# A change to a kernel

A Trainium2 kernel in raw Bass. Each change is traced through the code before it is run; then its result is given, and at the end why.

## The inputs

From the reference program:

~~~python
D_MODEL = 1024
BATCH = 1
SEQ = 512
DEPTH = 1
MEM_LEN = 256
MLA_HEADS = 8
MLA_NOPE_DIM = 64
MLA_ROPE_DIM = 32
MLA_V_DIM = 64
MLA_Q_LORA = 384
MLA_KV_LORA = 256
FOX_HEADS = 8
FOX_HEAD_DIM = 64
MEM_HEADS = 4
MEM_HEAD_DIM = 128
N_BRANCHES = 3
D_FF = 2816
BLOCK_Q = 128
ROPE_THETA = 10000.0
LN_EPS = 1e-5
RMS_EPS = 1e-6
DEEPNORM_ALPHA = (2.0 * DEPTH) ** 0.25
DEEPNORM_BETA = (8.0 * DEPTH) ** -0.25
MLA_W = MLA_HEADS * MLA_V_DIM
FOX_W = FOX_HEADS * FOX_HEAD_DIM
MEM_W = MEM_HEADS * MEM_HEAD_DIM
IN_COLS = MLA_Q_LORA + MLA_KV_LORA + MLA_ROPE_DIM + 3 * FOX_W + FOX_HEADS + MEM_W + N_BRANCHES * D_MODEL
kernel_name = "hybrid_mla_fox_memxattn_macaron_deepnorm"
_drawn_inputs = setup_inputs
def setup_inputs(seed: int = 0) -> dict:
    key = jax.random.key(seed)
    ks = jax.random.split(key, 32)
    L = DEPTH
    def nrm(k, shape, scale):
        return jax.random.normal(k, shape, jnp.float32) * scale
    x = nrm(ks[0], (BATCH, SEQ, D_MODEL), 1.0)
    mem = nrm(ks[1], (BATCH, MEM_LEN, D_MODEL), 1.0)
    start = jax.random.randint(ks[2], (BATCH, 1), 0, 1024, dtype=jnp.int32)
    positions = (start + jnp.arange(SEQ, dtype=jnp.int32)[None, :]).astype(jnp.int32)
    return {
        "x": x,
        "mem": mem,
        "positions": positions,
        "ln1_g": 1.0 + nrm(ks[3], (L, D_MODEL), 0.02),
        "ln1_b": nrm(ks[4], (L, D_MODEL), 0.02),
        "ffn1_w_in": nrm(ks[5], (L, D_MODEL, 2 * D_FF), D_MODEL ** -0.5),
        "ffn1_w_down": nrm(ks[6], (L, D_FF, D_MODEL), D_FF ** -0.5 * DEEPNORM_BETA),
        "w_in": nrm(ks[7], (L, D_MODEL, IN_COLS), D_MODEL ** -0.5),
        "b_gate": nrm(ks[8], (L, N_BRANCHES * D_MODEL), 0.01),
        "mla_q_norm": 1.0 + nrm(ks[9], (L, MLA_Q_LORA), 0.02),
        "mla_w_uq": nrm(ks[10], (L, MLA_Q_LORA, MLA_HEADS * (MLA_NOPE_DIM + MLA_ROPE_DIM)), MLA_Q_LORA ** -0.5),
        "mla_kv_norm": 1.0 + nrm(ks[11], (L, MLA_KV_LORA), 0.02),
        "mla_w_ukv": nrm(ks[12], (L, MLA_KV_LORA, MLA_HEADS * (MLA_NOPE_DIM + MLA_V_DIM)), MLA_KV_LORA ** -0.5),
        "fox_b_f": 2.0 + nrm(ks[13], (L, FOX_HEADS), 0.5),
        "mem_w_kv": nrm(ks[14], (L, D_MODEL, 2 * MEM_W), D_MODEL ** -0.5),
        "w_br_mla": nrm(ks[15], (L, MLA_W, D_MODEL), MLA_W ** -0.5),
        "w_br_fox": nrm(ks[16], (L, FOX_W, D_MODEL), FOX_W ** -0.5),
        "w_br_mem": nrm(ks[17], (L, MEM_W, D_MODEL), MEM_W ** -0.5),
        "w_out": nrm(ks[18], (L, D_MODEL, D_MODEL), D_MODEL ** -0.5 * DEEPNORM_BETA),
        "ln2_g": 1.0 + nrm(ks[19], (L, D_MODEL), 0.02),
        "ln2_b": nrm(ks[20], (L, D_MODEL), 0.02),
        "ffn2_w_in": nrm(ks[21], (L, D_MODEL, 2 * D_FF), D_MODEL ** -0.5),
        "ffn2_w_down": nrm(ks[22], (L, D_FF, D_MODEL), D_FF ** -0.5 * DEEPNORM_BETA),
        "ln3_g": 1.0 + nrm(ks[23], (L, D_MODEL), 0.02),
        "ln3_b": nrm(ks[24], (L, D_MODEL), 0.02),
    }
def setup_inputs(seed=0):
    import zlib
    import numpy as np
    out = dict(_drawn_inputs(seed))
    spreads = {}
    factors = {'ln1_g': 2.942,
     'b_gate': 34.779,
     'mla_q_norm': 8.0,
     'mla_kv_norm': 8.0,
     'fox_b_f': 3.046,
     'ln2_g': 2.806,
     'ln2_b': 2.919,
     'ln3_g': 8.443,
     'ln3_b': 8.278}
    for name, (base, spread) in spreads.items():
        noise = np.random.default_rng([zlib.crc32(name.encode()), seed]).standard_normal(out[name].shape)
        drawn = base * np.exp(spread * noise) if base else spread * noise
        out[name] = __import__('jax').numpy.asarray(drawn.astype(out[name].dtype))
    for name, factor in factors.items():
        out[name] = (out[name] * factor).astype(out[name].dtype)
    return out
~~~

## The kernel

This version passes the check below. Parts that the changes do not touch are left out, as marked.

~~~python
from contextlib import ExitStack
import numpy as np
import concourse.bass as bass
from concourse import mybir
F32 = mybir.dt.float32
F32R = mybir.dt.float32r
I32 = mybir.dt.int32
ALU = mybir.AluOpType
ACT = mybir.ActivationFunctionType
AX = mybir.AxisListType
P = 128
S, D, M = 512, 1024, 256
KD = D // P
NT = S // P
FF = 2816
NF = FF // P
HEADS, MEM_HEADS = 8, 4
NOPE, ROPE, DV = 64, 32, 64
QK_MLA = NOPE + ROPE
QL, KVL = 384, 256
KQ, KKV = QL // P, KVL // P
FOX_W = 512
ALPHA = 2.0 ** 0.25
# ... lines 24 to 33 left out
RING = 4
# ... lines 35 to 37 left out
B_MV = B_MK + 4
B_C = B_MV + 4
B_KF = B_C + KQ + KKV
# ... lines 41 to 46 left out
B_MG = B_FV2 + 2
# ... lines 48 to 50 left out
B_END = B_DN2 + NF
E_MK, E_MV, E_C, E_KF, E_MQ, E_FQK, E_UQ, E_K, E_V, E_FV, E_ALL = 0, 4, 6, 11, 13, 17, 25, 33, 41, 45, 49
J_MEM, J_MLA, J_FOX, J_END = 0, 4, 12, 20
# ... lines 54 to 56 left out
def shape_constants():
    c = np.zeros((P, 8), np.float32)
    half = ROPE // 2
# ... lines 60 to 68 left out
def layer_program(nc, x, mem, positions, ln1_g, ln1_b, ffn1_w_in, ffn1_w_down, w_in, b_gate,
                  mla_q_norm, mla_w_uq, mla_kv_norm, mla_w_ukv, fox_b_f, mem_w_kv, w_br_mla, w_br_fox,
                  w_br_mem, w_out, ln2_g, ln2_b, ffn2_w_in, ffn2_w_down, ln3_g, ln3_b, consts, out):
    with ExitStack() as ctx:
# ... lines 73 to 87 left out
        X = at("X", [P, NT, D], F32, 80 * K1)
        merged = at("merged", [P, KD, S], F32, 80 * K1)
        A = 96 * K1
# ... lines 91 to 93 left out
        Q = at("Q", [P, HEADS, S], F32, A)
        craw = at("craw", [P, KQ + KKV, S], F32, A)
# ... lines 96 to 98 left out
        cqhi = at("cqhi", [P, KQ, S], F32R, A + 20 * K1)
        cqlo = at("cqlo", [P, KQ, S], F32R, A + 26 * K1)
        V = at("V", [P, NT, 512], F32, A + 32 * K1)
        mv = at("mv", [P, 2, 512], F32, A + 32 * K1)
        rms = at("rms", [P, 2, S], F32, A + 36 * K1)
# ... lines 104 to 107 left out
        ckhi = at("ckhi", [P, KKV, S], F32R, A + 56 * K1)
        cklo = at("cklo", [P, KKV, S], F32R, A + 60 * K1)
# ... lines 110 to 116 left out
        T = PB + 5 * K1
        pthi = at("pthi", [P, 1024], F32R, T)
        ptlo = at("ptlo", [P, 1024], F32R, T + 4 * K1)
        res = at("res", [P, 2, D], F32, T)
        tabs = at("tabs", [P, 5, S], F32, 80 * K1)
        rtmp = at("rtmp", [P, S], F32, 90 * K1)
        G = T + 8 * K1
# ... lines 124 to 128 left out
        lng = at("lng", [P, D], F32, G)
        lnb = at("lnb", [P, D], F32, G + 4 * K1)
# ... lines 131 to 139 left out
        SM = Z + 3584
# ... lines 141 to 143 left out
        gq, bf = rms_gain[:, 0:KQ + KKV], rms_gain[:, 5:6]
        moments = at("moments", [P, 16], F32, SM + 160)
        stats = moments[:, 0:12].rearrange("p (a b) -> p a b", b=6)
        mvar, rstd = moments[:, 12:14], moments[:, 14:16]
# ... lines 148 to 151 left out
        ps = ctx.enter_context(nc.psum_tensor("ps", [P, 8, 512], F32))
        spill = nc.dram_tensor("spill_x1", (S, D), F32, kind="Internal").ap()
        def sem(name):
            return ctx.enter_context(nc.semaphore(name))
        w_raw = [sem(f"w_raw{i}") for i in range(RING)]
        w_hi, w_lo = sem("w_hi"), sem("w_lo")
        w_used = sem("w_used")
# ... lines 159 to 163 left out
        sp_out = sem("sp_out")
        f_rows = sem("f_rows")
        y_out = sem("y_out")
        pool_c = sem("pool_c")
        act_c = sem("act_c")
        t_done = sem("t_done")
        t_hi, t_lo = sem("t_hi"), sem("t_lo")
# ... lines 171 to 176 stand in the diff
        pj = sem("pj")
        sq_done, ss_done = sem("sq_done"), sem("ss_done")
        rm_sd, rm_r = sem("rm_sd"), sem("rm_r")
        cn, cn_hi, cn_lo = sem("cn"), sem("cn_hi"), sem("cn_lo")
        tb_v, tb_s = sem("tb_v"), sem("tb_s")
        fg_v, fg_s = sem("fg_v"), sem("fg_s")
        rp = sem("rp")
# ... lines 184 to 196 left out
        def wait(eng, s, v):
            if not isinstance(v, int) or v > 0:
                eng.wait_ge(s, v)
        def apart(eng, *held):
            if any(not isinstance(v, int) for v in held):
# ... lines 202 to 223 left out
        def before(br, i, p):
# ... lines 225 to 229 left out
            n, like, _ = block(B_MG + 16 * br + 2 * p - 2, i)
# ... lines 231 to 238 left out
        def _(sp):
            def load(b, src):
                n, like, lap = b
                apart(sp, n)
                wait(sp, w_lo, n - RING + 1)
# ... lines 244 to 246 left out
                sp.dma_start(dst, src).then_inc(w_raw[like % RING], 16)
# ... lines 248 to 269 left out
            sp.dma_start(cst[:], consts).then_inc(c_in, 16)
            first = up(B_UP1, ffn1_w_in)
            for t in range(2):
                sp.dma_start(X[:, t, :], xv[t]).then_inc(x_in[t], 16)
            load(block(B_UP1), kcols(ffn1_w_in, 0))
            for t in range(2, NT):
                sp.dma_start(X[:, t, :], xv[t]).then_inc(x_in[t], 16)
# ... lines 277 to 279 left out
            sp.dma_start(res[:, :, :], memv).then_inc(m_in, 16)
            with nc.allow_non_contiguous_dma(reason="small per-feature parameters"):
                sp.dma_start(bg[:], b_gate.rearrange("(c p) -> p c", p=P)).then_inc(k_in, 16)
                sp.dma_start(gq[:, 0:KQ], mla_q_norm.rearrange("(c p) -> p c", p=P)).then_inc(k_in, 16)
                sp.dma_start(gq[:, KQ:KQ + KKV], mla_kv_norm.rearrange("(c p) -> p c", p=P)).then_inc(k_in, 16)
                sp.dma_start(bf[0:HEADS, :], fox_b_f.rearrange("(p a) -> p a", a=1)).then_inc(k_in, 16)
            sp.dma_start(pos[64:96, :], positions.partition_broadcast(ROPE)).then_inc(k_in, 16)
# ... lines 287 to 299 left out
            for t in range(NT):
                wait(sp, lnc, 6 * (t + 1))
                sp.dma_start(spill[t * P:(t + 1) * P, :], X[:, t, :]).then_inc(sp_out, 16)
# ... lines 303 to 306 left out
            n, like, lap = block(B_KF)
            wait(sp, w_lo, n - RING + 1)
            kfv = raw[:, n % RING, :].rearrange("p (k m) -> p k m", m=P)
            sp.dma_start(kfv[:, :, 64:96], kcols(w_in, C_KPE, ROPE)).then_inc(w_raw[n % RING], 16)
            with nc.allow_non_contiguous_dma(reason="eight columns"):
                sp.dma_start(kfv[:, :, 96:104], kcols(w_in, C_FLOG, HEADS)).then_inc(kf_in, 16)
# ... lines 313 to 325 left out
            wait(sp, fg_v, 7)
            wait(sp, rp, 12)
            for r0, s0 in ((64, 1), (65, 2), (66, 0), (67, 0), (96, 0), (97, 0), (98, 3), (99, 4)):
                sp.dma_start(Kt[r0:r0 + 1, :, :], tabs[0:HEADS, s0, :]).then_inc(f_rows, 16)
            for b, (w_br, gate) in enumerate(((w_br_mem, 2), (w_br_mla, 0), (w_br_fox, 1))):
# ... lines 331 to 335 left out
            wait(sp, ms_lo, KD)
            wait(sp, sp_out, 16 * NT)
            for t in range(NT):
                sp.dma_start(X[:, t, :], spill[t * P:(t + 1) * P, :]).then_inc(x_in[t], 16)
# ... lines 340 to 345 left out
            wait(sp, lnc, 6 * 2 * NT)
            ln_params(ln3_g, ln3_b)
            with sp.Fori(2, NF // 2) as i:
                second(i)
            dn2 = down(B_DN2, ffn2_w_down)
            with sp.Fori(0, NF // 4) as i:
# ... lines 352 to 361 stand in the diff
            nc.gpsimd.memset(maskF[:], 0.0).then_inc(pool_c, 1)
            nc.gpsimd.memset(ones[:], 1.0).then_inc(pool_c, 1)
            pool.wait_ge(pool_c, 3)
            nc.gpsimd.affine_select(out=ident[:], in_=ident[:], compare_op=ALU.not_equal, fill=1.0, base=0,
                                    pattern=[[-1, P]], channel_multiplier=1).then_inc(pool_c, 1)
            nc.gpsimd.affine_select(out=maskF[:], in_=maskF[:], compare_op=ALU.is_ge, fill=NEG, base=0,
                                    pattern=[[-1, P]], channel_multiplier=1).then_inc(pool_c, 1)
            def low(b):
                n, like, lap = b
                v = wcols(like)
                pool.wait_ge(w_hi, n + 1)
                nc.gpsimd.tensor_tensor(v(wlo), v(raw), v(whi).bitcast(F32), ALU.subtract).then_inc(w_lo, 1)
# ... lines 374 to 381 left out
                for j in range(RING):
                    low(block(B_MG + 3 + j, i))
            for n in range(B_MG + 47, B_OUT + 3):
                low(block(n))
            with pool.Fori(0, (B_END - B_OUT - 3) // RING) as i:
                for j in range(RING):
# ... lines 388 to 393 stand in the diff
                n, like, lap = b
                v = wcols(like)
                act.wait_ge(w_raw[like % RING], lap * 16 + 16)
                if like == B_KF:
                    act.wait_ge(kf_in, 16)
                wait(act, w_used, n - RING + 1)
# ... lines 400 to 405 left out
            def sd(q):
                act.wait_ge(lnc, 6 * q + 3)
                nc.scalar.activation(rstd[:, q % 2:q % 2 + 1], mvar[:, 1:2], ACT.Sqrt,
                                     bias=cst[:, 2:3]).then_inc(ln_sd, 1)
            def up(b0, h0):
                def body(i):
                    for p in range(2):
                        na, la, _ = block(b0 + 2 * p, i)
                        f = i * 2 + p
                        act.wait_ge(w_used, na + 1)
                        wait(act, h_done, f + h0 - 1)
# ... lines 417 to 420 left out
            def hidden_hi(f, slot, h0, after=None):
                apart(act, f)
                act.wait_ge(h_done, f + h0 + 1)
                if after is not None:
                    act.wait_ge(w_used, after)
                nc.scalar.activation(hhi[:, slot, :], row(h, f), ACT.Copy).then_inc(hs_hi, 1)
            def ffn(b0, b1, h0, start):
# ... lines 428 to 433 left out
                with act.Fori(0, 4) as i:
                    for j in range(RING):
                        n, _, _ = block(b1 + j, i)
# ... lines 437 to 441 left out
            def evac(dst, src, done_sem, done, **kw):
                act.wait_ge(done_sem, done)
                nc.scalar.activation(dst, src, ACT.Identity if kw else ACT.Copy, **kw).then_inc(ev, 1)
# ... lines 445 to 539 left out
            def head(kind, J, hd, pair, p, more, nxt, a, b, after=lambda qt: None):
                j = J(0)
                src = v_source(kind, hd)
                apart(act, j)
                wait(act, pv_done, j)
                nc.scalar.activation(v_parts(kind)[0], src, ACT.Copy).then_inc(sv_hi, 1)
                def probs_hi(kb):
                    w = S if kind == "mem" else S - P * kb
                    off = PT_OFF[kind != "mem"][kb]
                    act.wait_ge(pt_done, pt_first(j) + kb + 1)
                    nc.scalar.activation(pthi[:, off:off + w], ps[:, 2 + kb % 2, 0:w],
                                         ACT.Copy).then_inc(ph_done, 1)
                probs_hi(0)
                probs_hi(1)
                after(-1)
                for qt in range(NT):
                    if qt >= 2 and kind != "mem":
                        probs_hi(qt)
                    if more:
                        exponentials(kind, J(1), 1 - p, qt)
                    after(qt)
                if nxt is not None:
                    stage(*nxt)
                a()
                apart(act, j)
                act.wait_ge(pv_done, j + 1)
                if kind == "mem":
                    nc.scalar.activation(MQ[:, hd, :], ps[:, 4 + p, :], ACT.Copy).then_inc(o_done, 1)
                else:
                    t = Q if kind == "mla" else FQK
                    nc.scalar.activation(rows(t, 64 * p, 64 * p + 64, pair), ps[64:128, 4 + p, :],
                                         ACT.Copy).then_inc(oc_done, 1)
                b()
            memory_query(0)
            stage("mem", 0, 0, 0, 0)
            for c, width in enumerate((QL, KVL)):
                act.wait_ge(ss_done, c + 1)
                nc.scalar.activation(rms[:, c, :], ps[:, 2 + c, :], ACT.Sqrt, scale=1.0 / width,
                                     bias=cst[:, 3:4]).then_inc(rm_sd, 1)
# ... lines 579 to 586 left out
            for hd in range(MEM_HEADS):
                n = B_FQK + 2 * hd
                def fill_a():
                    evac(FQK[:, 2 * hd, :], ps[:, 6, :], w_used, n + 1)
                    high(block(n + 4))
                def fill_b():
                    evac(FQK[:, 2 * hd + 1, :], ps[:, 7, :], w_used, n + 2)
                    high(block(n + 5))
                    if hd in (1, 2):
                        for c in (range(KQ) if hd == 1 else range(KQ, KQ + KKV)):
                            act.wait_ge(cn, c + 1)
                            dst = cqhi[:, c, :] if c < KQ else ckhi[:, c - KQ, :]
                            nc.scalar.activation(dst, craw[:, c, :], ACT.Copy).then_inc(cn_hi, 1)
                nxt = ("mem", hd + 2, hd + 2, 0, hd % 2) if hd + 2 < MEM_HEADS else None
                head("mem", lambda d: hd + d, hd, None, hd % 2, hd + 1 < MEM_HEADS, nxt, fill_a, fill_b)
            def split_hi(src, br, c):
                act.wait_ge(o_done, (MEM_HEADS, J_FOX, J_END)[br])
                if br:
                    act.wait_ge(w_used, B_MG + 16 * br)
                nc.scalar.activation(ohi[:, c, :], src[:, c, :], ACT.Copy).then_inc(os_hi, 1)
            for hd in range(HEADS):
                evac(Q[0:QK_MLA, hd, :], ps[0:QK_MLA, hd % 4, :],
                     *((pj, hd + 1) if hd < 7 else (w_used, B_UQ + KQ)))
            for n in range(B_UQ, B_UQ + KQ):
                high(block(n + 4))
            nc.scalar.activation(kh[64:96, :], kf[64:96, :], ACT.Copy).then_inc(kr, 1)
            for n in (B_FV, B_FV + 1):
                high(block(n + 4))
            for c in range(4):
                split_hi(MQ, 0, c)
            for hd in range(HEADS):
                evac(Kt[0:NOPE, hd, :], ps[0:NOPE, hd % 4, :], pj, HEADS + hd)
            for t in range(NT):
                evac(V[:, t, :], ps[:, t, :], *((pj, 2 * HEADS + t) if t < 3 else (w_used, B_UKV + KKV)))
            act.wait_ge(rp, 12)
            act.wait_ge(ev, E_V + NT)
            stage("mla", J_MLA, 0, 0, 0)
            for n in (B_UKV, B_UKV + 1, B_FV2):
                high(block(n + 4))
# ... lines 626 to 633 stand in the diff
                apart(act, g)
                act.wait_ge(w_used, n + 1)
                wait(act, mg_done, g)
                bank = 6
                bcol = (2, 0, 1)[br] * 8
                b_ap = bg[:, bcol + d:bcol + d + 1] if isinstance(d, int) else bg[:, bass.ds(d + bcol, 1)]
                nc.scalar.activation(sig[:], ps[:, bank, :], ACT.Tanh, scale=0.5, bias=b_ap).then_inc(sg_done, 1)
            def branch_heads(kind, br, j0):
                def body(i, last=False):
                    for p in range(2):
                        hd = i * 2 + p
                        prev = before(br, i, p)
                        def after(qt):
                            if prev is not None and qt == -1:
                                n, _, b, d, g = prev
# ... lines 649 to 660 stand in the diff
                            nxt = ("fox", J_FOX + p, p, 0, p) if kind == "mla" else None
                        head(kind, lambda d: i * 2 + (j0 + p + d), hd, i, p, kind == "mla" or not (last and p == 1),
                             nxt, a, lambda: None, after)
                body(0)
# ... lines 665 to 671 stand in the diff
            gate(b, n, d, g)
            high(block(n + 4))
            for c in range(4):
                split_hi(FQK, 2, c)
            high(block(n + 5))
            def merge(i):
                for p in range(2):
                    n, _, _ = block(B_MG + 32 + 2 * p, i)
# ... lines 680 to 702 left out
            with act.Fori(0, 4) as i:
                for j in range(RING):
                    n, _, _ = block(B_DN2 + j, i)
# ... lines 706 to 713 left out
        def _(dve):
            def turned_lo(g, t):
                dve.wait_ge(t_hi, g + 1)
                nc.vector.tensor_tensor(xlo[:, :, t * P:(t + 1) * P],
                                        ps[:, 2 * t:2 * t + 2, :].rearrange("p a (k m) -> p (a k) m", m=P),
                                        xhi[:, :, t * P:(t + 1) * P].bitcast(F32), ALU.subtract).then_inc(t_lo, 1)
            def norm(q):
                t = q % NT
                r = res[:, q % 2, :]
                yv = ps[:, 2 * t:2 * t + 2, :].rearrange("p a n -> p (a n)")
                if t < NT - 1:
                    dve.wait_ge(y_done, (NT - 1) * (q // NT) + t + 1)
                else:
                    dve.wait_ge(w_used, (B_MK, B_UP2, B_END)[q // NT])
# ... lines 728 to 733 stand in the diff
                nc.vector.bn_stats(stats[:, 1, :], r[:, 512:1024]).then_inc(lnc, 1)
                dve.wait_ge(lnc, 6 * q + 2)
# ... lines 736 to 741 stand in the diff
                                               ALU.add).then_inc(lnc, 1)
            def up(b0, h0):
                def body(i):
                    for p in range(2):
                        nb, _, _ = block(b0 + 2 * p + 1, i)
                        f = i * 2 + p
                        dve.wait_ge(sl_done, f + h0 + 1)
                        dve.wait_ge(w_used, nb + 1)
                        nc.vector.scalar_tensor_tensor(row(h, f), stmp[:, p, :], 0.5, ps[:, 2 * p + 1, :],
                                                       ALU.mult, ALU.mult).then_inc(h_done, 1)
                return body
            def hidden_lo(f, slot, h0):
                dve.wait_ge(hs_hi, f + h0 + 1)
                nc.vector.tensor_tensor(hlo[:, slot, :], row(h, f), hhi[:, slot, :].bitcast(F32),
                                        ALU.subtract).then_inc(hs_lo, 1)
            def ffn(b0, b1, h0, start):
                body = up(b0, h0)
# ... lines 759 to 771 left out
            for kb in range(2):
                dve.wait_ge(t_hi, NT + kb + 1)
                nc.vector.tensor_tensor(mTlo[:, :, kb * P:(kb + 1) * P],
                                        ps[:, 4 + 2 * kb:6 + 2 * kb, :].rearrange("p a (k m) -> p (a k) m", m=P),
                                        mThi[:, :, kb * P:(kb + 1) * P].bitcast(F32), ALU.subtract).then_inc(t_lo, 1)
# ... lines 777 to 793 left out
            nc.vector.tensor_scalar(tabs[R, 0, :], pos[R, :], cst[R, 0:1], None, ALU.mult).then_inc(tb_v, 1)
            dve.wait_ge(tb_v, 1)
            nc.vector.tensor_scalar(tabs[R, 1, :], tabs[R, 0, :], 1.0 / two_pi, magic, ALU.mult, ALU.add).then_inc(tb_v, 1)
            dve.wait_ge(tb_v, 2)
            nc.vector.tensor_scalar(tabs[R, 1, :], tabs[R, 1, :], magic, None, ALU.subtract).then_inc(tb_v, 1)
            for n, c in enumerate(parts):
                dve.wait_ge(tb_v, 3 + n)
                nc.vector.scalar_tensor_tensor(tabs[R, 0, :], tabs[R, 1, :], -c, tabs[R, 0, :], ALU.mult,
                                               ALU.add).then_inc(tb_v, 1)
# ... lines 803 to 805 left out
            for c in range(KQ + KKV):
                dve.wait_ge(ev, E_C + c + 1)
                nc.vector.tensor_tensor(csq[:, c, :], craw[:, c, :], craw[:, c, :], ALU.mult).then_inc(sq_done, 1)
            for n, (a, b) in enumerate(((0, 1), (3, 4), (0, 2))):
                dve.wait_ge(sq_done, KQ + KKV + (n if n == 2 else 0))
                nc.vector.tensor_tensor(csq[:, a, :], csq[:, a, :], csq[:, b, :], ALU.add).then_inc(sq_done, 1)
            swap = [(k + ROPE // 2) % ROPE for k in range(ROPE)]
            def rotate(v, t, sin, cos, before):
                wait(dve, rp, before)
                nc.vector.stream_shuffle(t, v, swap).then_inc(rp, 1)
                dve.wait_ge(rp, before + 1)
                nc.vector.tensor_tensor(t, t, sin, ALU.mult).then_inc(rp, 1)
                nc.vector.tensor_tensor(v, v, cos, ALU.mult).then_inc(rp, 1)
                dve.wait_ge(rp, before + 3)
                nc.vector.tensor_tensor(v, v, t, ALU.add).then_inc(rp, 1)
            dve.wait_ge(tb_s, 3)
            dve.wait_ge(ev, E_KF + 2)
# ... lines 823 to 826 left out
            nc.vector.scalar_tensor_tensor(tabs[H8, 3, :], kf[H8, :], 0.0, tabs[H8, 2, :], ALU.min,
                                           ALU.subtract).then_inc(fg_v, 1)
            dve.wait_ge(fg_v, 2)
            nc.vector.tensor_tensor_scan(tabs[H8, 0, :], tabs[H8, 4, :], tabs[H8, 3, :], 0.0, ALU.add,
                                         ALU.add).then_inc(fg_v, 1)
# ... lines 832 to 834 left out
            nc.vector.tensor_tensor(tabs[H8, 2, :], tabs[H8, 0, :], tabs[H8, 1, :], ALU.subtract).then_inc(fg_v, 1)
            nc.vector.tensor_scalar(tabs[H8, 3, :], tabs[H8, 1, :], -1.0, None, ALU.mult)
            dve.wait_ge(fg_v, 5)
            nc.vector.tensor_scalar(tabs[H8, 4, :], tabs[H8, 2, :], -1.0, None, ALU.mult).then_inc(fg_v, 1)
# ... lines 839 to 854 left out
            def v_source(kind, hd):
# ... lines 856 to 858 left out
                if isinstance(hd, int):
                    return t[:, :, hd * DV:(hd + 1) * DV]
                return t[:, :, bass.ds(hd * DV, DV)]
            def row_max(kind, j, p, qt):
                nk = M if kind == "mem" else P * (qt + 1)
                dve.wait_ge(s_done, j * 4 + qt + 1)
                nc.vector.tensor_reduce(nmax[:, 4 * p + qt:4 * p + qt + 1], ps[:, qt % 2, 0:nk], AX.X, ALU.max,
                                        negate=True).then_inc(mx_done, 1)
            def normalise(kind, j, p, qt):
                nk = M if kind == "mem" else P * (qt + 1)
                off = M * qt if kind == "mem" else P * qt * (qt + 1) // 2
                col = slice(4 * p + qt, 4 * p + qt + 1)
                dve.wait_ge(ex_done, j * 4 + qt + 1)
                nc.vector.reciprocal(rinv[:, col], rsum[:, col]).then_inc(rc_done, 1)
                dve.wait_ge(rc_done, j * 4 + qt + 1)
                nc.vector.tensor_scalar(prob[p][:, off:off + nk], prob[p][:, off:off + nk], rinv[:, col], None,
                                        ALU.mult).then_inc(pn_done, 1)
            def first_softmax(kind, j):
                for qt in range(NT):
                    row_max(kind, j, 0, qt)
# ... lines 879 to 885 stand in the diff
                high, low = v_parts(kind)
                nc.vector.tensor_tensor(low, src, high.bitcast(F32), ALU.subtract).then_inc(sv_lo, 1)
                def probs_lo(kb):
                    w = S if kind == "mem" else S - P * kb
                    off = PT_OFF[kind != "mem"][kb]
                    dve.wait_ge(ph_done, pt_first(j) + kb + 1)
                    nc.vector.tensor_tensor(ptlo[:, off:off + w], ps[:, 2 + kb % 2, 0:w],
                                            pthi[:, off:off + w].bitcast(F32), ALU.subtract).then_inc(pl_done, 1)
                probs_lo(0)
                probs_lo(1)
                for qt in range(NT):
                    if qt >= 2 and kind != "mem":
                        probs_lo(qt)
                    if more:
                        row_max(kind, J(1), 1 - p, qt)
                        if qt:
                            normalise(kind, J(1), 1 - p, qt - 1)
                    if between is not None:
# ... lines 904 to 916 stand in the diff
                    nc.vector.tensor_tensor(o, ps[0:64, 4 + p, :], o, ALU.add).then_inc(o_done, 1)
            dve.wait_ge(ev, E_MQ + 1)
            stage("mem", 0, 0, 0, 0)
# ... lines 920 to 944 stand in the diff
                                        ALU.subtract).then_inc(os_lo, 1)
            dve.wait_ge(w_used, B_UQ + KQ)
            for half in range(2):
                hs = slice(4 * half, 4 * half + 4)
                dve.wait_ge(ev, E_UQ + 4 * half + 4)
                rotate(Q[R, hs, :], Kt[R, hs, :], tabs[R, 2:3, :].to_broadcast([ROPE, 4, S]),
                       tabs[R, 3:4, :].to_broadcast([ROPE, 4, S]), 4 + 4 * half)
            dve.wait_ge(kr, 1)
            nc.vector.tensor_tensor(kl[64:96, :], kf[64:96, :], kh[64:96, :].bitcast(F32), ALU.subtract).then_inc(kr, 1)
# ... lines 954 to 959 left out
            def merge(br, n, d, g, ybank):
                dve.wait_ge(sg_done, g + 1)
                dve.wait_ge(w_used, n + 1)
                if br == 0:
                    nc.vector.scalar_tensor_tensor(row(merged, d), sig[:], 1.0, ps[:, ybank, :], ALU.add,
                                                   ALU.mult).then_inc(mg_done, 1)
                else:
                    nc.vector.scalar_tensor_tensor(sig[:], sig[:], 1.0, ps[:, ybank, :], ALU.add, ALU.mult).then_inc(mt_done, 1)
                    dve.wait_ge(mt_done, g - 8 + 1)
                    nc.vector.tensor_tensor(row(merged, d), row(merged, d), sig[:], ALU.add).then_inc(mg_done, 1)
            def merge_before(br, i, p):
                prev = before(br, i, p)
                if prev is not None:
                    n, _, b, d, g = prev
                    merge(b, n + 1, d, g, 7)
            def branch_heads(kind, br, j0):
                def body(i, last=False):
                    for p in range(2):
                        hd = i * 2 + p
                        def fill():
                            merge_before(br, i, p)
                            if br == 1 and isinstance(i, int) and hd == 0:
                                for c in range(4):
                                    split_lo(Q, 1, c)
                        if not last:
                            nxt = (kind, i * 2 + (j0 + p + 2), i * 2 + (p + 2), i + 1, p)
                        else:
                            nxt = ("fox", J_FOX + p, p, 0, p) if kind == "mla" else None
                        head(kind, lambda d: i * 2 + (j0 + p + d), hd, i, p, kind == "mla" or not (last and p == 1),
                             nxt, fill)
# ... lines 990 to 998 left out
            with dve.Fori(0, 4) as i:
                for p in range(2):
                    n, _, _ = block(B_MG + 32 + 2 * p + 1, i)
                    d = i * 2 + p
                    merge(2, n, d, i * 2 + (16 + p), (7, 5)[p])
                    dve.wait_ge(ms_hi, d + 1)
                    nc.vector.scalar_tensor_tensor(row(mlo, d), row(merged, d), 0.5, row(mhi, d).bitcast(F32),
                                                   ALU.mult, ALU.subtract).then_inc(ms_lo, 1)
# ... lines 1007 to 1014 stand in the diff
            def wv(t, like, m=P):
                return t[:, like % RING, :].rearrange("p (k m) -> p k m", m=m)
            def three(k):
                return ((0, 0), (0, 1), (1, 0))[k]
            def product(m, like, out_ap, rh, rl, last, cols=slice(0, P)):
                k, (a, b) = m // 3, three(m % 3)
                return mm(out_ap, wv((whi, wlo)[a], like)[:, k, cols], (rh, rl)[b](k), start=m == 0, stop=m == last)
            def feature_block(b, bank, cols=slice(0, P), rh=None, rl=None, width=S):
                n, like, _ = b
                pe.wait_ge(w_lo, n + 1)
                rh = rh or (lambda k: xhi[:, k, :])
                rl = rl or (lambda k: xlo[:, k, :])
                rows_out = cols.stop - cols.start
                for m in range(3 * KD):
                    ins = product(m, like, ps[0:rows_out, bank, 0:width], rh, rl, 3 * KD - 1, cols)
                ins.then_inc(w_used, 1)
            def turn(g, src, bank, ready=None):
                for k in range(KD):
# ... lines 1033 to 1041 stand in the diff
            def up(b0, h0):
                def body(i):
                    for p in range(2):
                        f = i * 2 + p
                        wait(pe, h_done, f + h0 - 1)
                        feature_block(block(b0 + 2 * p, i), 2 * p)
                        feature_block(block(b0 + 2 * p + 1, i), 2 * p + 1)
                return body
            def first_up(b0, g, between=()):
                for half in range(2):
                    cols = slice(half * (S // 2), (half + 1) * (S // 2))
                    pe.wait_ge(t_lo, g + 2 * half + 2)
                    for j in range(RING):
                        if half == 0:
                            pe.wait_ge(w_lo, b0 + j + 1)
                        for m in range(3 * KD):
                            ins = product(m, b0 + j, ps[:, j, cols], lambda k: xhi[:, k, cols],
                                          lambda k: xlo[:, k, cols], 3 * KD - 1)
                        if half == 1:
                            ins.then_inc(w_used, 1)
                        if half == 0 and j % 2 == 1 and between:
                            turn_tile(1, between[j // 2])
            def hidden(slot):
                return (lambda t: hhi[:, slot, t * P:(t + 1) * P]), (lambda t: hlo[:, slot, t * P:(t + 1) * P])
            def turn_tile(L, t):
                pe.wait_ge(lnc, 6 * (L * NT + t + 1))
# ... lines 1068 to 1073 stand in the diff
                            pe.wait_ge(w_lo, b0 + c + 1)
                        ins = token_block(b0 + c, t, sh, sl, False, c == RING - 1)
                        if t == NT - 1:
                            ins.then_inc(w_used, 1)
                        if t < NT - 1 and c == RING - 1:
                            ins.then_inc(y_done, 1)
                        if t + c == 3 and t >= 2 and L < 2:
                            turn_tile(L, t - 2)
            def down(b1, h0, L):
                def one(b, f, slot, first):
                    n, like, _ = b
                    pe.wait_ge(hs_lo, f + h0 + 1)
                    pe.wait_ge(w_lo, n + 1)
                    sh, sl = hidden(slot)
                    order = (2, 3, 0, 1) if first else range(NT)
                    for t in order:
                        if first and t == 0:
                            pe.wait_ge(h_done, h0 + NF)
                        ins = token_block(like, t, sh, sl, first, False)
                    ins.then_inc(w_used, 1)
# ... lines 1094 to 1120 left out
            pe.wait_ge(ev, E_MK + 2)
            for j in range(4):
                n, like, _ = block(B_MV + j)
# ... lines 1124 to 1130 left out
                ins.then_inc(w_used, 1)
# ... lines 1132 to 1134 left out
            for j in range(KQ + KKV):
                pe.wait_ge(ev, E_MK + min(j + 3, 4))
                feature_block(block(B_C + j), j + 2)
            feature_block(block(B_KF), 7, cols=slice(64, 104))
            def memory_query(j):
                pe.wait_ge(ev, (E_C + 3, E_C + 4, E_C + 5, E_KF + 2)[j])
                feature_block(block(B_MQ + j), 4 + j)
            memory_query(0)
            pe.wait_ge(ev, E_C + 2)
            pe.wait_ge(sq_done, KQ + KKV + 3)
# ... lines 1145 to 1147 left out
            def logits(kind, j, qt):
# ... lines 1149 to 1154 left out
                wait(pe, ex_done, j * 4 + (qt - 1))
# ... lines 1156 to 1163 left out
            def head(kind, J, p, nxt, fill, cuts):
# ... lines 1165 to 1182 left out
                def values(kb):
# ... lines 1184 to 1193 left out
                    hi, lo = pthi[:, off:off + w], ptlo[:, off:off + w]
# ... lines 1195 to 1238 left out
            for hd in range(MEM_HEADS):
                def fill(lo, hi):
                    for m in range(lo, hi):
                        k, m1 = m // 24, m % 24
                        n = B_FQK + 2 * hd + k
                        if m1 == 0:
                            pe.wait_ge(w_lo, n + 1)
                            pe.wait_ge(ev, (E_MQ + 3 + k) if hd == 0 else E_FQK + 2 * (hd - 1) + k + 1)
                        ins = product(m1, n, ps[:, 6 + k, :], lambda k: xhi[:, k, :], lambda k: xlo[:, k, :], 23)
                        if m1 == 23:
                            ins.then_inc(w_used, 1)
# ... lines 1250 to 1269 left out
            def fox_values(j, tiles=range(NT)):
                n = B_FV + j if j < 2 else B_FV2 + j - 2
                pe.wait_ge(w_lo, n + 1)
                for t in tiles:
                    for k in range(2):
                        for a, b in ((0, 0), (0, 1), (1, 0)):
                            ins = mm(ps[:, 4 + t, :], (xhi, xlo)[a][:, 2 * j + k, t * P:(t + 1) * P],
                                     wv((whi, wlo)[b], n, 512)[:, k, :], start=j == 0 and k == 0 and a + b == 0,
                                     stop=j == 3 and k == 1 and a == 1)
                if tiles[-1] == NT - 1:
                    ins.then_inc(w_used, 1)
# ... lines 1281 to 1337 left out
            for kind, br, j0 in (("mla", 0, J_MLA), ("fox", 1, J_FOX)):
                def two_heads(i, last=False):
                    for p in range(2):
                        prev = before(br, i, p)
                        ng, lg, _ = block(B_MG + 16 * br + 2 * p, i)
                        def fill(lo, hi):
                            for m in range(lo, hi):
                                if m >= 12:
                                    gate_part(m - 12, ng, lg, i * 2 + (8 * br + p))
                                elif prev is not None:
                                    n, like, b, _, g = prev
                                    branch_part(m, n + 1, like + 1, b, g)
                        nxt = kind if not (last and p == 1) else ("fox" if kind == "mla" else None)
# ... lines 1351 to 1356 left out
            n, like, b, _, g = before(2, 0, 0)
            for m in range(12):
                branch_part(m, n + 1, like + 1, b, g)
            with pe.Fori(0, 4) as i:
                for p in range(2):
                    ng, lg, _ = block(B_MG + 32 + 2 * p, i)
# ... lines 1363 to 1405 left out
~~~

## The check

Each version is built for the chip and then run in the instruction-level simulator with its race detector on. The run must end, and the outputs must be finite and agree with the reference within bounds. A version can fail by a data race, a semaphore race, a deadlock, NaN or inf, wrong values, a read of memory that it has not written, or a refusal by the build. The simulator fills memory that was never written with NaN and refuses most reads of bytes that still belong to an earlier tile.

## Change 1, to the kernel above

~~~diff
--- before.py
+++ after.py
@@ -171,6 +171,8 @@
         sl_done, h_done = sem("sl_done"), sem("h_done")
         hs_hi, hs_lo = sem("hs_hi"), sem("hs_lo")
         y_done = sem("y_done")
+        x3_gain, x3_done = sem("x3_gain"), sem("x3_done")
+        fin = sem("fin")
         lnc = sem("lnc")
         ln_sd = sem("ln_sd")
         ev = sem("ev")
@@ -352,10 +354,14 @@
                 dn2(i)
             for f in range(NF // 4 * 4, NF):
                 load(block(B_DN2 + f), down_rows(ffn2_w_down, f * P))
-            for t in range(NT):
-                wait(sp, lnc, 6 * (2 * NT + t + 1))
+            for t in range(NT - 1):
+                sp.wait_ge(x3_done, t + 1)
                 sp.dma_start(out[t * P:(t + 1) * P, :], X[:, t, :]).then_inc(y_out, 16)
-            sp.wait_ge(y_out, 16 * NT)
+            for half in range(2):
+                sp.wait_ge(fin, 6 + 2 * half)
+                cols = slice(512 * half, 512 * (half + 1))
+                sp.dma_start(out[3 * P:4 * P, cols], X[:, 3, cols]).then_inc(y_out, 16)
+            sp.wait_ge(y_out, 16 * (NT + 1))
         @blk.gpsimd
         def _(pool):
             nc.gpsimd.memset(ident[:], 0.0).then_inc(pool_c, 1)
@@ -388,6 +394,12 @@
                     low(block(B_OUT + 3 + j, i))
             for n in range(B_OUT + 3 + (B_END - B_OUT - 3) // RING * RING, B_END):
                 low(block(n))
+            for t in range(NT - 1):
+                pool.wait_ge(lnc, 6 * (2 * NT + t) + 6)
+                r = res[:, t % 2, :]
+                nc.gpsimd.tensor_tensor(r, r, lng[:], ALU.mult).then_inc(x3_gain, 1)
+                pool.wait_ge(x3_gain, t + 1)
+                nc.gpsimd.tensor_tensor(X[:, t, :], r, lnb[:], ALU.add).then_inc(x3_done, 1)
         @blk.scalar
         def _(act):
             def high(b):
@@ -626,8 +638,10 @@
             for qt in range(NT):
                 exponentials("mla", J_MLA, 0, qt)
             stage("mla", J_MLA + 1, 1, 0, 1)
-            for t in (2, 0, 3, 1):
+            def fox_values(t):
                 evac(FV[:, t, :], ps[:, 4 + t, :], w_used, B_FV2 + 2)
+            fox_values(2)
+            fox_values(0)
             high(block(B_FV2 + 5))
             act.wait_ge(kr, 2)
             def gate(br, n, d, g):
@@ -649,12 +663,16 @@
                                 gate(b, n, d, g)
                             if prev is not None and qt == 1:
                                 high(block(B_MG + 16 * br + 2 * p + 2, i))
+                            if isinstance(i, int) and i == p == 0 and br == 1 and qt >= 2:
+                                for c in (2 * qt - 4, 2 * qt - 3):
+                                    split_hi(Q, 1, c)
+                            if isinstance(i, int) and i == p == br == 0 and qt in (0, 1):
+                                fox_values(3 - 2 * qt)
                         def a():
                             if prev is not None:
                                 high(block(B_MG + 16 * br + 2 * p + 3, i))
-                            if br == 1 and isinstance(i, int) and hd == 0:
-                                for c in range(4):
-                                    split_hi(Q, 1, c)
+                            elif br == 0:
+                                act.wait_ge(ev, E_ALL)
                         if not last:
                             nxt = (kind, i * 2 + (j0 + p + 2), i * 2 + (p + 2), i + 1, p)
                         else:
@@ -665,7 +683,6 @@
                 with act.Fori(1, 3) as i:
                     body(i)
                 body(3, True)
-            act.wait_ge(ev, E_ALL)
             branch_heads("mla", 0, J_MLA)
             branch_heads("fox", 1, J_FOX)
             n, _, b, d, g = before(2, 0, 0)
@@ -728,6 +745,7 @@
                 dve.wait_ge(x_in[t], 32 if q >= NT else 16)
                 dve.wait_ge(g_in, 32 * (q // NT + 1))
                 wait(dve, lnc, 6 * q)
+                wait(dve, x3_done, q - 2 * NT - 1)
                 nc.vector.scalar_tensor_tensor(r, X[:, t, :], ALPHA, yv, ALU.mult, ALU.add).then_inc(lnc, 1)
                 dve.wait_ge(lnc, 6 * q + 1)
                 nc.vector.bn_stats(stats[:, 0, :], r[:, 0:512])
@@ -736,6 +754,11 @@
                 nc.vector.bn_aggr(mvar, moments[:, 0:12]).then_inc(lnc, 1)
                 dve.wait_ge(ln_sd, q + 1)
                 nc.vector.reciprocal(rstd[:, q % 2:q % 2 + 1], rstd[:, q % 2:q % 2 + 1]).then_inc(lnc, 1)
+                if q >= 2 * NT:
+                    dve.wait_ge(lnc, 6 * q + 4)
+                    nc.vector.tensor_scalar(r, r, mvar[:, 0:1], rstd[:, q % 2:q % 2 + 1], ALU.subtract,
+                                            ALU.mult).then_inc(lnc, 2)
+                    return
                 nc.vector.scalar_tensor_tensor(r, r, mvar[:, 0:1], lng[:], ALU.subtract, ALU.mult).then_inc(lnc, 1)
                 dve.wait_ge(lnc, 6 * q + 5)
                 nc.vector.scalar_tensor_tensor(X[:, t, :], r, rstd[:, q % 2:q % 2 + 1], lnb[:], ALU.mult,
@@ -879,7 +902,7 @@
                     if qt:
                         normalise(kind, j, 0, qt - 1)
                 normalise(kind, j, 0, NT - 1)
-            def head(kind, J, hd, pair, p, more, nxt, fill, between=None):
+            def head(kind, J, hd, pair, p, more, nxt, fill=None, between=None):
                 j = J(0)
                 src = v_source(kind, hd)
                 dve.wait_ge(sv_hi, j + 1)
@@ -904,13 +927,11 @@
                         between(qt)
                 if more:
                     normalise(kind, J(1), 1 - p, NT - 1)
-                if kind != "mem":
+                if fill is not None:
                     fill()
                 if nxt is not None:
                     stage(*nxt)
-                if kind == "mem":
-                    fill()
-                else:
+                if kind != "mem":
                     o = rows(Q if kind == "mla" else FQK, 64 * p, 64 * p + 64, pair)
                     apart(dve, j)
                     dve.wait_ge(oc_done, J(1 - J_MLA))
@@ -920,25 +941,22 @@
             first_softmax("mem", 0)
             stage("mem", 1, 1, 0, 1)
             for hd in range(MEM_HEADS):
-                def reciprocal_rms(part):
-                    cols = slice(part * P, (part + 1) * P)
-                    dve.wait_ge(rm_sd, hd + 1)
-                    nc.vector.reciprocal(rms[:, hd, cols], rms[:, hd, cols]).then_inc(rm_r, 1)
-                def fill():
-                    if hd in (1, 2):
-                        cs = range(KQ) if hd == 1 else range(KQ, KQ + KKV)
+                def between(qt):
+                    if hd < 2:
+                        cols = slice(qt * P, (qt + 1) * P)
+                        dve.wait_ge(rm_sd, hd + 1)
+                        nc.vector.reciprocal(rms[:, hd, cols], rms[:, hd, cols]).then_inc(rm_r, 1)
+                    for c in (((), (), (), ()), ((0,), (1,), (2,), ()), ((), (), (3,), (4,)), ((), (), (), ()))[hd][qt]:
                         dve.wait_ge(rm_r, NT * hd)
-                        for c in cs:
-                            nc.vector.scalar_tensor_tensor(craw[:, c, :], craw[:, c, :], gq[:, c:c + 1],
-                                                           rms[:, 0 if c < KQ else 1, :], ALU.mult,
-                                                           ALU.mult).then_inc(cn, 1)
-                        for c in cs:
-                            hi, lo = (cqhi[:, c, :], cqlo[:, c, :]) if c < KQ else (ckhi[:, c - KQ, :], cklo[:, c - KQ, :])
-                            dve.wait_ge(cn_hi, c + 1)
-                            nc.vector.tensor_tensor(lo, craw[:, c, :], hi.bitcast(F32), ALU.subtract).then_inc(cn_lo, 1)
+                        nc.vector.scalar_tensor_tensor(craw[:, c, :], craw[:, c, :], gq[:, c:c + 1],
+                                                       rms[:, 0 if c < KQ else 1, :], ALU.mult,
+                                                       ALU.mult).then_inc(cn, 1)
+                    for c in (((), (), (), ()), ((), (), (), ()), ((0,), (1,), (2,), ()), ((3,), (4,), (), ()))[hd][qt]:
+                        hi, lo = (cqhi[:, c, :], cqlo[:, c, :]) if c < KQ else (ckhi[:, c - KQ, :], cklo[:, c - KQ, :])
+                        dve.wait_ge(cn_hi, c + 1)
+                        nc.vector.tensor_tensor(lo, craw[:, c, :], hi.bitcast(F32), ALU.subtract).then_inc(cn_lo, 1)
                 nxt = ("mem", hd + 2, hd + 2, 0, hd % 2) if hd + 2 < MEM_HEADS else None
-                head("mem", lambda d: hd + d, hd, None, hd % 2, hd + 1 < MEM_HEADS, nxt, fill,
-                     reciprocal_rms if hd < 2 else None)
+                head("mem", lambda d: hd + d, hd, None, hd % 2, hd + 1 < MEM_HEADS, nxt, between=between)
             def split_lo(src, br, c):
                 dve.wait_ge(os_hi, 4 * br + c + 1)
                 nc.vector.tensor_tensor(olo[:, c, :], src[:, c, :], ohi[:, c, :].bitcast(F32),
@@ -1007,8 +1025,32 @@
             TG2 = TG1 + NT
             layer_norm(1, TG2)
             ffn(B_UP2, B_DN2, NF, 0)
-            for t in range(NT):
+            for t in range(NT - 1):
                 norm(2 * NT + t)
+            q = 3 * NT - 1
+            halves = [slice(0, 512), slice(512, 1024)]
+            dve.wait_ge(x3_done, 2)
+            dve.wait_ge(lnc, 6 * q)
+            for h2 in range(2):
+                if h2 == 0:
+                    dve.wait_ge(y_done, 3 * (NT - 1) + 1)
+                else:
+                    dve.wait_ge(w_used, B_END)
+                nc.vector.scalar_tensor_tensor(res[:, 1, halves[h2]], X[:, 3, halves[h2]], ALPHA, ps[:, 6 + h2, :],
+                                               ALU.mult, ALU.add).then_inc(fin, 1)
+                dve.wait_ge(fin, h2 * 2 + 1)
+                nc.vector.bn_stats(stats[:, h2, :], res[:, 1, halves[h2]]).then_inc(fin, 1)
+            dve.wait_ge(fin, 4)
+            nc.vector.bn_aggr(mvar, moments[:, 0:12]).then_inc(lnc, 3)
+            dve.wait_ge(ln_sd, q + 1)
+            nc.vector.reciprocal(rstd[:, 1:2], rstd[:, 1:2]).then_inc(lnc, 1)
+            for h2 in range(2):
+                r = res[:, 1, halves[h2]]
+                nc.vector.scalar_tensor_tensor(r, r, mvar[:, 0:1], lng[:, halves[h2]], ALU.subtract,
+                                               ALU.mult).then_inc(fin, 1)
+                dve.wait_ge(fin, 2 * h2 + 5)
+                nc.vector.scalar_tensor_tensor(X[:, 3, halves[h2]], r, rstd[:, 1:2], lnb[:, halves[h2]], ALU.mult,
+                                               ALU.add).then_inc(fin, 1)
         @blk.tensor
         def _(pe):
             mm = nc.tensor.matmul
@@ -1033,9 +1075,9 @@
                     ins = nc.tensor.transpose(ps[:, bank + k // 4, (k % 4) * P:(k % 4 + 1) * P],
                                               src[:, k * P:(k + 1) * P], ident[:])
                 ins.then_inc(t_done, 1)
-            def token_block(like, t, sh, sl, start, stop):
+            def token_block(like, t, sh, sl, start, stop, halves=(0, 1)):
                 for a, b in ((sh, whi), (sh, wlo), (sl, whi)):
-                    for half in range(2):
+                    for half in halves:
                         ins = mm(ps[:, 2 * t + half, :], a(t), b[:, like % RING, half * 512:(half + 1) * 512],
                                  start=start and a is sh and b is whi, stop=stop and a is sl)
                 return ins
@@ -1068,6 +1110,15 @@
                 turn(NT + 2 + L * NT + t, X[:, t, :], 2 * t)
             def finish(b0, sources, L):
                 for t in range(NT):
+                    if L == 2 and t == NT - 1:
+                        for half in range(2):
+                            for c, (sh, sl, _, _) in enumerate(sources):
+                                ins = token_block(b0 + c, t, sh, sl, False, c == RING - 1, (half,))
+                                if half == 1:
+                                    ins.then_inc(w_used, 1)
+                            if half == 0:
+                                ins.then_inc(y_done, 1)
+                        return
                     for c, (sh, sl, ready, count) in enumerate(sources):
                         if t == 0:
                             pe.wait_ge(ready, count)
~~~

### Trace

1. Hunks in order.
 - Semaphores `x3_gain`, `x3_done`, `fin` are added.
 - SP: rows 0..2 of `out` go on `x3_done`, row 3 as two column halves on `fin`; the final `y_out` total changes.
 - Pool: gain and bias of the third norm, touching `res`, `lng`, `lnb`, `X`.
 - ACT: FV evacuations of tiles 3 and 1 (banks 7 and 5) move into the first mla head; `split_hi(Q, 1, c)` moves to qt 2 and 3 of the first fox head; the `E_ALL` wait moves into `a()`.
 - DVE `norm`: an `x3_done` wait and an early return for q >= 8.
 - DVE memory heads: `fill` becomes `between`, touching `craw`, `rms`, `cqlo`, `cklo`, `cn`, `cn_lo`.
 - DVE tail: q = 11 by halves, touching `fin`, `lnc`, banks 6 and 7.
 - PE: `token_block` takes `halves`; `finish` has a separate path for L = 2, t = 3.

2. Does `lnc` still add up? For q = 8, 9, 10 the increments are 1 (scaled add), 1 (second `bn_stats`), 1 (`bn_aggr`), 1 (`reciprocal`), then `.then_inc(lnc, 2)`: 6 in all, so 54, 60, 66. For q = 11, `bn_aggr` adds 3, giving 69, which is what `act.wait_ge(lnc, 6 * q + 3)` needs, and the reciprocal makes 70. The SP wait for 72 is deleted, and Pool asks for 54, 60 and 66. No printed wait needs 72. The Trainium skill's overview says compute semaphores increment by 1; the new steps of 2 and 3 go beyond that wording. The language allows a count argument there, so a refusal remains a small possibility.

3. Pool against DVE on `res`. Pool t = 0 uses `res[:, 0]` after `lnc` 54, t = 1 `res[:, 1]` after 60, t = 2 `res[:, 0]` after 66. DVE q = 10 rewrites `res[:, 0]` after `wait(dve, x3_done, q - 2 * NT - 1)`, which is 1. The tail rewrites `res[:, 1]` after `dve.wait_ge(x3_done, 2)`. For q <= 9 the value is at most 0 and the helper skips it. Between the two Pool operations `pool.wait_ge(x3_gain, t + 1)` orders the in-place write. `lng` and `lnb` were waited for by DVE with `g_in` 96 before `lnc` rose, so Pool inherits that. `X[:, t]` was read by DVE before 6q+1. All Pool operands are SBUF. These accesses close.

4. Can Pool's new work hang? It follows every `low` up to `B_END`. Those wait on `w_hi`, which ACT issues before it can be held by a third norm, and on no `x3_*` semaphore. DVE q = 10 waits for Pool t = 0, which waits only for q = 8. No cycle.

5. The new `tensor_scalar` takes `mvar[:, 0:1]` and `rstd`, both fp32 pointer scalars, which the skill's VectorE page requires to share a dtype. `dve.wait_ge(lnc, 6 * q + 4)` covers the reciprocal. The result (r - mean) * rstd, then gain, then bias, is the same formula reordered. Legal and correct.

6. Tail by halves. `y_done` collects 3 per layer: 6 before L = 2, then 7, 8, 9, and half 0 makes 10, matching `3 * (NT - 1) + 1`. DVE then reads bank 6 while PE writes bank 7, different banks. Half 1 adds four to `w_used`, reaching `B_END` with the last, and PE completes matmuls in order. Each c increments only after both halves have used its weights. The `w_lo` and `ready` waits stand in the t = 0 branch and remain executed. `fin` runs 1, 2 for half 0, 3, 4 for half 1, then 5, 6, 7, 8; DVE waits 1, 3, 4, 5, 7. SP waits 6 and 8, each the count at which that half of X is written.

7. Is `rstd` protected in the tail? The reciprocal raises `lnc`, yet the X write waits only on `fin` 5. That `fin` increment belongs to a later instruction on the same strict-FIFO engine, so reaching it implies the reciprocal finished. The kernel already uses that form: the first `bn_stats` has no increment and its reader waits on the second one's. `mvar` is covered by `ln_sd`, which follows `lnc` 69. `y_out` gets 3 + 2 DMAs, 80, equal to `16 * (NT + 1)`. Closed.

8. FV evacuation order is still 2, 0, 3, 1, so `ev` reaches 47 before the heads and 48, 49 at qt 0 and 1. Is bank 5 or 7 overwritten early? Bank 5 is written by values of head p = 1, which needs that head's `ph_done`, issued by ACT after `a()` with `act.wait_ge(ev, E_ALL)`. Bank 7 is first needed by `branch_part` in head p = 1. PE in head p = 0 issues logits of the next head, whose qt = 3 waits for the exponential of qt = 1, which ACT issues after the evacuation of tile 3. The order is there.

9. Would a consumer wait for `E_ALL` before letting ACT reach qt = 1? ACT needs `pt_done` and the next head's exponentials first, so a PE or DVE wait on 49 ahead of those would hang. The PE lines 1281 to 1337 and DVE lines 954 to 959 are left out. The order 6, 4, 7, 5 of the banks fits progressive waits, but this is not settled by printed lines.

10. `split_hi(Q, 1, c)` now runs at qt = 2 (c = 0, 1) and qt = 3 (c = 2, 3). It waits `o_done` 12, raised at the end of the previous DVE head, and `w_used` B_MG + 16, raised when branch block B_MG + 15 ends. That block is m = 0..11 of the first fox head's fill, ahead of the gate part. At that point ACT has issued `probs_hi(2)` and three exponentials, so PE can proceed up to the values of the last block. Only a fill cut that put m = 11 after those would hang; the cuts are left out. `ohi` is protected by that same `w_used` wait. DVE's `split_lo` still follows on `os_hi`.

11. Memory heads. hd = 0 gives `rm_r` 1..4; hd = 1 does 5..8 and scales c = 0, 1, 2 after `rm_r` 4; hd = 2 scales c = 3, 4 after 8. `cn` thus counts 1..5 in c order, as ACT's `cn` c + 1 expects. The low parts run at hd = 2 (c = 0..2) and hd = 3 (c = 3, 4), waiting for `cn_hi` from ACT's `fill_b` at the end of heads 1 and 2. Those ends need `pv_done`, fed by `probs_lo` that DVE issued in the earlier head. No cycle.

12. WAR with Q: `Q` and `craw` both start at A, each index taking 2 KiB, so `Q[:, 3]` and `Q[:, 4]` overlie `craw[:, 3]` and `craw[:, 4]`. DVE now reads those two in hd = 3, after its `probs_lo`, so `pv_done` of that head no longer orders the read before ACT's `evac(Q[0:QK_MLA, hd, :], ...)`. That evacuation waits `pj` 4 and 5, which follows PE's query projection. If PE waits `cn_lo` 5 before it, the read is ordered; if only 3, a race opens. PE lines 1250 to 1269 are left out. For c = 0..2, head 3's `pl_done` orders the reads.

13. Forecast: every printed count and bank agrees. The riskiest new access is DVE's late read of `craw[:, 3]` and `craw[:, 4]`, whose closing PE wait is unprinted; a data race there ranks first among the possibilities, then a hang from an unprinted `E_ALL` wait or fill cut. For the new tail, `dve.wait_ge(x3_done, 2)` closes the reuse of `res`. No failure follows from the printed lines, so a pass is more likely.

Verdict before the run: it passes the check (chance of passing: 69 in 100).

### Result

The version failed with a data race.

~~~text
RaceCondition: Single-core race (core 0)
WRITE(Q_59) without proper synchronization with prior op READ(craw_60) which is DVE instruction #195, but this WRITE is only synchronized with DVE instructions through #194.
Prior Instruction I-2835 : DVE TensorTensor wait:S[cn_hi]>=4 out=[dt.float32r@cklo_74_set:[[1024, 128], [1, 512]]] in=[dt.float32@craw_60_set+1536:[[2560, 128], [1, 512]], dt.float32@ckhi_73_set:[[1024, 128], [1, 512]]] op=AluOpType.subtract  update:S[cn_lo]++1
Current Instruction I-1235 : ACT Activation wait:S[pj]>=4 out=[dt.float32@Q_59_set+1536:[[4096, 96], [1, 512]]] in=[dt.float32@ps_set+1536:[[4096, 96], [1, 512]], 0, 1, 0] func=ActivationFunctionType.Copy  update:S[ev]++1
~~~

## Trying a fix

Step 12 found it: the ACT write of `Q[:, 3]` waits `pj` 4, so it knows DVE only through #194, while DVE #195 reads `craw[:, 3]` for `cklo`. The repair makes ACT wait for `cn_lo` 5, covering index 4 too.

~~~diff
--- before.py
+++ after.py
@@ -617,4 +617,5 @@
                     act.wait_ge(w_used, B_MG + 16 * br)
                 nc.scalar.activation(ohi[:, c, :], src[:, c, :], ACT.Copy).then_inc(os_hi, 1)
+            act.wait_ge(cn_lo, KQ + KKV)
             for hd in range(HEADS):
                 evac(Q[0:QK_MLA, hd, :], ps[0:QK_MLA, hd % 4, :],
~~~

The fifth `cn_lo` follows both late reads in DVE order, so every evacuation onto `craw` comes after them. No cycle opens: those subtractions need only `cn_hi` 4 and 5, which ACT issued at the end of head 2, and `probs_hi` of head 3, also issued earlier. `cn_lo` totals five by the printed lines. The remaining risk is a second fault in the moved FV evacuations or the early `split_hi`, whose PE partners are left out; a pass is likelier. Chance of passing: 82 in 100.

The patched version passed the check.

The pass confirms that ordering ACT after the late `craw` reads closes the race; the patched version was not run on a chip. The patch cures the fault and keeps the whole change. Standing before the loop, it also holds the evacuations of indices 0 to 2, which did not need it, and so orders them after the last two subtractions as well. A wait from index 3 on would be another place.

## Why change 1 failed

The deciding rule is unordered access to shared bytes, from the message. Before the change both late subtractions stood in head 2's `fill`, ahead of head 3's `probs_lo`, so `act.wait_ge(pv_done, j + 1)` ordered them before the query evacuations. The Trainium skill's architecture page says engines are independent and unsynchronised access is a real hazard, so a chip could compute a wrong `cklo` (not run).

The trace in hindsight. Step 12 found the exact pair and the lost `pv_done` ordering, then stopped at "If PE waits `cn_lo` 5 before it, the read is ordered; if only 3, a race opens."

The printed code leans to 3. `mla_w_uq` has `MLA_Q_LORA` = 384 rows, so `KQ` = 3 blocks, and the last query evacuation waits `B_UQ + KQ`. The query projection needs only `cqhi` and `cqlo`, c = 0..2. `cklo` feeds the key and value projection, whose `pj` counts start at `HEADS`. A data wait for 3 was therefore likely before `pj` 4, and nothing printed made ACT wait for c = 3. Step 13 then wrote "a pass is more likely" over an open race.

The hang raised in steps 9 and 10 did not occur: the patched version keeps those lines and passes.

To carry over. When a read is moved past the instruction whose semaphore ordered it before an aliased buffer's overwrite, look for another wait that covers that read's own index, and work out from the producer's operands which counts it needs.
